# A change to a kernel

A Trainium2 kernel in Tile. Each change is traced through the code before it is run; then its result is given, and at the end why.

## The inputs

From the reference program:

~~~python
D_MODEL = 1024
BATCH = 1
SEQ = 256
DEPTH = 2
GRID_W = 64
CTX_LEN = 256
CHUNK = 128
CONV_W = 5
RMS_EPS = 1e-6
LN_EPS = 1e-5
ROPE_BASE = 10000.0
SSD_HEADS = 16
SSD_HEAD_DIM = 64
SSD_INNER = SSD_HEADS * SSD_HEAD_DIM
SSD_GROUPS = 4
SSD_STATE = 128
SSD_CONV_DIM = SSD_INNER + 2 * SSD_GROUPS * SSD_STATE
RET_HEADS = 4
RET_QK_DIM = 128
RET_V_DIM = 256
RET_QK = RET_HEADS * RET_QK_DIM
RET_V = RET_HEADS * RET_V_DIM
AB_IN_SIZES = (SSD_INNER, SSD_CONV_DIM, SSD_HEADS, RET_QK, RET_QK, RET_V, RET_V)
AB_IN = sum(AB_IN_SIZES)
AB_SPLITS = tuple(sum(AB_IN_SIZES[:i + 1]) for i in range(len(AB_IN_SIZES) - 1))
AB_OUT = SSD_INNER + RET_V
MLSTM_HEADS = 4
MLSTM_INNER = 2 * D_MODEL
MLSTM_HEAD_DIM = MLSTM_INNER // MLSTM_HEADS
QKV_BLOCK = 4
N_QKV_BLOCKS = MLSTM_INNER // QKV_BLOCK
N_GATES = 4 * MLSTM_HEADS
FFN_HIDDEN = -(-(8 * D_MODEL) // (3 * 256)) * 256
N_EVEN = (DEPTH + 1) // 2
N_ODD = DEPTH // 2
kernel_name = 'hybrid_ssd_retention_mlstm_dit'
~~~

The reference program's inputs, by name, type and shape:

~~~text
x: float32 [1, 256, 1024]
c: float32 [1, 1024]
ctx: float32 [1, 256, 1024]
c_ctx: float32 [1024]
ada_w: float32 [2, 1024, 6144]
ada_b: float32 [2, 6144]
norm_mix_w: float32 [2, 1024]
norm_ffn_w: float32 [2, 1024]
ffn_w1: float32 [2, 1024, 2816]
ffn_w3: float32 [2, 1024, 2816]
ffn_w2: float32 [2, 2816, 1024]
ab_in_w: float32 [1, 1024, 6160]
ab_conv_w: float32 [1, 5, 2048]
ab_conv_b: float32 [1, 2048]
ssd_dt_bias_f: float32 [1, 16]
ssd_dt_bias_b: float32 [1, 16]
ssd_a_log_f: float32 [1, 16]
ssd_a_log_b: float32 [1, 16]
ssd_d: float32 [1, 16]
ssd_norm_w: float32 [1, 1024]
ret_logit_f: float32 [1, 4]
ret_logit_b: float32 [1, 4]
ab_out_w: float32 [1, 2048, 1024]
ml_up_w: float32 [1, 1024, 4096]
ml_conv_w: float32 [1, 5, 2048]
ml_conv_b: float32 [1, 2048]
ml_wq: float32 [1, 512, 4, 4]
ml_wk: float32 [1, 512, 4, 4]
ml_wv: float32 [1, 512, 4, 4]
ml_gate_w: float32 [1, 6144, 16]
ml_gate_b: float32 [1, 16]
ml_norm_w: float32 [1, 2048]
ml_skip: float32 [1, 2048]
ml_down_w: float32 [1, 2048, 1024]
final_norm_w: float32 [1024]
~~~

## The kernel

This version passes the check below. Parts that the changes do not touch are left out, as marked.

~~~python
import math
from contextlib import ExitStack
import numpy as np
import concourse.bass as bass
from concourse import mybir
from concourse._compat import with_exitstack
F32 = mybir.dt.float32
F32R = mybir.dt.float32r
AF = mybir.ActivationFunctionType
ALU = mybir.AluOpType
AX = mybir.AxisListType
PSUM = bass.MemoryType.PSUM
DRAM = bass.MemoryType.DRAM
P = 128
D = 1024
KD = 8
T = 512
NCH = 4
FH = 2816
KF = 22
FPARTS = ((0, 8), (8, 16), (16, 22))
RMS_EPS = 1e-6
LN_EPS = 1e-5
NEG = -1e30
NAF = 3
def _mtile(w, cols, ks):
    return np.concatenate([w[k * P:(k + 1) * P, cols] for k in ks], axis=1)
def _cols(v):
    return np.ascontiguousarray(v.reshape(-1, P).T)
def host_pack(i):
# ... lines 31 to 96 left out
    ], axis=1)
    o["rowp"] = np.concatenate([
        a["ssd_dt_bias_f"][0], a["ssd_dt_bias_b"][0], a["ssd_a_log_f"][0], a["ssd_a_log_b"][0],
        a["ssd_d"][0], a["ret_logit_f"][0], a["ret_logit_b"][0], a["ml_gate_b"][0],
# ... lines 101 to 107 left out
        np.eye(P, dtype=np.float32), tri_u, tri_l,
# ... lines 109 to 115 left out
    cc, ss = np.cos(ang), np.sin(ang)
    o["rope"] = np.concatenate([
        np.concatenate([cc, cc], axis=0), np.concatenate([-ss, ss], axis=0)], axis=1).astype(np.float32)
    mm = np.zeros((P, 4, T), np.float32)
# ... lines 120 to 129 left out
PC = {}
# ... lines 131 to 135 left out
NPRM = _o
RC = {"dtb": 0, "alog": 32, "ssdd": 64, "retl": 80, "gb": 88}
NROW = 104
class _Bg:
    def __init__(self):
        self.gens = []
    def add(self, gen, first=False):
        self.gens.insert(0 if first else len(self.gens), gen)
    def step(self, n=1):
        for _ in range(n):
            gens, self.gens = self.gens, []
            self.gens = [g for g in gens if next(g, self) is not self] + self.gens
    def drain(self):
        while self.gens:
            self.step()
@with_exitstack
def tile_hybrid(ctx, tc, A, out, dbg=None):
    nc = tc.nc
    V, S, G, TE = nc.vector, nc.scalar, nc.gpsimd, nc.tensor
    sb = ctx.enter_context(tc.tile_pool(name="sb", bufs=1))
    psp = ctx.enter_context(tc.tile_pool(name="psp", bufs=1, space=PSUM))
    l0 = ExitStack()
    pool = [l0.enter_context(tc.tile_pool(name="l0", bufs=1))]
    dr = ctx.enter_context(tc.tile_pool(name="dr", bufs=1, space=DRAM))
    uid = [0]
    def nm(p):
        uid[0] += 1
        return f"{p}_{uid[0]}"
    def const(shape, name, dt=F32, scoped=False):
        return (pool[0] if scoped else sb).tile(list(shape), dt, tag=name, name=name, bufs=1)
    def s2(p="s2", shape=(P, 512), dt=F32):
        return sb.tile(list(shape), dt, tag="s2", name=nm(p), bufs=36)
    def s4(p, shape=(P, NCH, 256)):
        return pool[0].tile(list(shape), F32, tag="s4", name=nm(p), bufs=8)
    def small(p, shape, bufs=2, dt=F32):
        return pool[0].tile(list(shape), dt, tag="sm_" + p, name=nm(p), bufs=bufs)
    def mmps(shape=(P, 512)):
        return psp.tile(list(shape), F32, tag="mm", name=nm("mm"), bufs=4)
    def scps(shape=(P, 512)):
        return psp.tile(list(shape), F32, tag="sc", name=nm("sc"), bufs=4)
    def dump(name, ap):
        if dbg is not None and name in dbg:
            nc.sync.dma_start(out=dbg[name], in_=ap)
    def f32v(t):
        return t.bitcast(F32)
    def tt(eng, o, a, b, op):
        eng.tensor_tensor(out=o, in0=a, in1=b, op=op)
    bg = _Bg()
    ctx.enter_context(tc.manual_schedule(engines={mybir.EngineType.SP}))
    CT_, LT_, ALL = slice(0, 256), slice(256, 512), slice(0, 512)
    prm = const([P, NPRM], "prm")
    rowp = const([P, NROW], "rowp")
    cst = const([P, 4 * P], "cst")
    xt = const([P, KD, T], "xt")
# ... lines 190 to 196 left out
    V.memset(ones, 1.0)
    mhalf = const([P, 4], "mhalf")
    V.memset(mhalf, -0.5)
    epsc = const([P, 1], "epsc")
    V.memset(epsc, RMS_EPS)
    def pc(name, k, n=1):
        return prm[:, PC[name] + k:PC[name] + k + n]
    mod = [[const([P, KD, 2], f"mod{l}{c}") for c in range(6)] for l in range(2)]
    amix = [const([P, KD, 2], f"amix{l}") for l in range(2)]
    affn = [const([P, KD, 2], f"affn{l}") for l in range(2)]
    def ada_steps(l):
        order = [(k % 2, k // 2) for k in range(16)] if l == 1 else []
        order += [(c, k) for c in range(2, 6) for k in range(KD)]
        for n, (c, k) in enumerate(order, 0 if l == 1 else 2 * (KD - NAF)):
            streams = (0,) if (l == 1 and c >= 2) else (0, 1)
            raw = pool[0].tile([P, D], F32, tag="adaraw", name=nm("ada"), bufs=2)
            nc.sync.dma_start(out=raw, in_=A[f"ada{l}"][n])
            for st in streams:
                junk = pool[0].tile([P, D], mybir.dt.bfloat16, tag="adajunk", name=nm("junk"), bufs=1)
                V.scalar_tensor_tensor(out=junk, in0=raw, scalar=1.0, in1=cbc[:, st, :], op0=ALU.mult,
                                       op1=ALU.mult, accum_out=mod[l][c][:, k, st:st + 1])
            if c < 2:
                mod_fin(l, c, k, 1, len(streams))
            elif k == KD - 1:
                mod_fin(l, c, 0, KD, len(streams))
            yield (c, k)
    def ada_load(k):
        ts = []
        for i in range(2):
            t = s4("adaf", (P, 4, 256))
            src = A["adaf"][k, :, i, :] if k < NAF else A["ada0"][2 * (k - NAF) + i]
            nc.sync.dma_start(out=t, in_=src.rearrange("p (a b) -> p a b", a=4))
            ts.append(t)
        return ts
    def ada_split(k, ts, units):
        for n, (st, c) in enumerate(((0, 0), (0, 1), (1, 0), (1, 1))):
            raw = ts[c].rearrange("p a b -> p (a b)")
            to = mod[0][c][:, k, st:st + 1]
            if n < units:
                junk = pool[0].tile([P, D], mybir.dt.bfloat16, tag="adajunk", name=nm("junk"), bufs=1)
                V.scalar_tensor_tensor(out=junk, in0=raw, scalar=1.0, in1=cbc[:, st, :], op0=ALU.mult,
                                       op1=ALU.mult, accum_out=to)
            else:
                pr = pool[0].tile([P, D], F32, tag="adaraw", name=nm("ada"), bufs=2)
                tt(G, pr, raw, cbc[:, st, :], ALU.mult)
                S.activation(pr, pr, AF.Identity, accum_out=to)
    def ada_rows(ts):
        p = scps()
        for kk in range(KD):
            TE.matmul(p[0:2, 0:256], lhsT=cfeat[:, kk, :], rhs=ts[kk // 4][:, kk % 4, :], start=kk == 0,
                      stop=kk == KD - 1)
        row = s2("arow")
        S.copy(out=row[0:2, 0:256], in_=p[0:2, 0:256])
        return p, row
    def ada_cols(k, p, row):
        for c in range(2):
            TE.transpose(p[:, 256 + 2 * c:258 + 2 * c], row[0:2, c * P:(c + 1) * P], ident[0:2, 0:2])
        for c in range(2):
            mod_fin(0, c, k, 1, 2, p[:, 256 + 2 * c:258 + 2 * c].unsqueeze(1))
    def cbc_make(st):
        for i in range(2):
            p = mmps()
            TE.matmul(p, lhsT=ones[0:1, :], rhs=cbc[0:1, st, i * 512:(i + 1) * 512], start=True, stop=True)
            S.activation(cbc[:, st, i * 512:(i + 1) * 512], p, AF.Silu)
    def mod_fin(l, c, k, n, ns, src=None):
        m = mod[l][c][:, k:k + n, :ns]
        b = pc("adab", l * 48 + c * 8 + k, n).unsqueeze(2).to_broadcast([P, n, ns])
        tt(V, m, m if src is None else src, b, ALU.add)
        if c in (1, 4):
            w = pc("nmix" if c == 1 else "nffn", l * 8 + k, n).unsqueeze(2).to_broadcast([P, n, ns])
            dst = (amix if c == 1 else affn)[l][:, k:k + n, :ns]
            V.scalar_tensor_tensor(out=dst, in0=m, scalar=1.0, in1=w, op0=ALU.add, op1=ALU.mult)
    def ada_all():
        yield from ada_steps(0)
        yield from ada_steps(1)
    adagen = ada_all()
    adadone, adaquota = [0], [0.0]
    def ada(n, upto=80):
        adaquota[0] = min(adaquota[0] + n, upto)
        while adadone[0] + 1 <= adaquota[0]:
            next(adagen, None)
            adadone[0] += 1
    plan = []
    wready = []
    wpos = [0]
    wraws = []
    def wload():
        if wpos[0] >= len(plan) or len(wraws) >= 3:
            return
        raw = sb.tile([P, 1024], F32, tag="wraw", name=nm("wraw"), bufs=3)
        nc.sync.dma_start(out=raw, in_=plan[wpos[0]])
        wpos[0] += 1
        wraws.append(raw)
    def wprep():
        if not wraws:
            wload()
        if not wraws:
            return
        raw = wraws.pop(0)
        H = sb.tile([P, 1024], F32R, tag="wH", name=nm("wH"), bufs=4)
        L = sb.tile([P, 1024], F32R, tag="wL", name=nm("wL"), bufs=4)
        S.copy(out=H, in_=raw)
        tt(G if wpos[0] - len(wraws) - 1 in on_pool else V, L, raw, f32v(H), ALU.subtract)
        wready.append((H, L))
    def wnext(ahead=3):
        while len(wready) < ahead and (wraws or wpos[0] < len(plan)):
            wprep()
        while len(wraws) < 2 and wpos[0] < len(plan):
            wload()
        return wready.pop(0)
    UNITS = [("R", 0), ("R", 1), ("G", 0), ("O", 2), ("G", 1), ("R", 2), ("O", 0), ("G", 2), ("G", 3), ("R", 3),
             ("O", 1), ("O", 3)]
    DECAY = {("O", 2): 1, ("R", 2): 2, ("G", 2): 3}
    plan += [A["win"][24 + k] for k in (0, 1, 6, 7)]
    for kind, n in UNITS:
        if kind == "O":
            plan += [A["wout"][n * 4 + k] for k in range(4)]
        else:
            b = (n if kind == "G" else 4 + n) * 6
            plan += [A["win"][b + k] for k in range(2 if kind == "R" and n < 2 else 0, 6)]
    def plan_ffn(l):
        r = []
        for pi, (lo, hi) in enumerate(FPARTS):
            for m in range(lo, hi):
                r += [A["f13"][(l * KF + m) * 2], A["f13"][(l * KF + m) * 2 + 1]]
            r += [A["f2"][(l * 3 + pi) * 8 + m] for m in range(KD)]
        return r
    plan += plan_ffn(0)
    nz = len(plan) + 16
    on_pool = {nz + i for i in (-15, -13, -11, -8, -6, -3, 9, 19, 25)} | {12, 14, 15, 31, 43, 56, 70, 71, 74}
    plan += [A["wup"][m] for m in range(32)]
    plan += [A["wdn"][n] for n in range(16)]
    plan += plan_ffn(1)
    def mm3(o, pairs, first=True, last=True):
        n = len(pairs)
        for i, ((lh, ll), (rh, rl)) in enumerate(pairs):
            TE.matmul(o, lhsT=lh, rhs=rh, start=first and i == 0, stop=False)
            TE.matmul(o, lhsT=lh, rhs=rl, start=False, stop=False)
            TE.matmul(o, lhsT=ll, rhs=rh, start=False, stop=last and i == n - 1)
    def wk(w, k, n=P, o=0):
        return tuple(t[:, k * n + o:k * n + o + P] for t in w)
    def cols(hl, sl):
        return tuple(t[:, sl] for t in hl)
    def rstd_a(accs, t0, t1, scale, eps, on_s=False):
        n = t1 - t0
        p0 = scps()
        for i, a in enumerate(accs):
            for t in range(n):
                TE.matmul(p0[:, t:t + 1], lhsT=a[:, (t0 + t) * P:(t0 + t + 1) * P], rhs=ones[:, 0:1],
                          start=i == 0 and t == 0, stop=i == len(accs) - 1 and t == n - 1)
        r = sb.tile([P, 4], F32, tag="rstd", name=nm("rstd"), bufs=2)
        if on_s:
            S.activation(r[:, :n], p0[:, :n], AF.Identity, bias=epsc, scale=scale)
        else:
            V.tensor_scalar(out=r[:, :n], in0=p0[:, :n], scalar1=scale, scalar2=eps, op0=ALU.mult, op1=ALU.add)
        tt(G, r[:, :n], r[:, :n], mhalf[:, :n], ALU.pow)
        return r
    def rstd_b(r, n):
        p1 = scps()
        for t in range(n):
            TE.transpose(p1[:, t * P:(t + 1) * P], r[:, t:t + 1].to_broadcast([P, P]), ident)
        return p1
    class Acc:
        def __init__(self, eng, last=1, vfrom=0):
            self.acc, self.eng, self.last, self.vfrom, self.tail = s2("acc"), eng, last, vfrom, {}
        def add(self, m, sl):
            if m == 0:
                S.activation(self.acc[:, sl], xt[:, m, sl], AF.Square)
                return
            t = s2("sq")
            S.activation(t[:, sl], xt[:, m, sl], AF.Square)
            if m < KD - self.last:
                tt(self.eng if m < self.vfrom else V, self.acc[:, sl], self.acc[:, sl], t[:, sl], ALU.add)
            else:
                self.tail.setdefault(sl.start, []).append(t)
        def parts(self, sl):
            return [self.acc] + self.tail[sl.start]
    class Split:
        def __init__(self, packed=False):
            if packed:
                self.c, self.l = (s2("hp", (P, 2, 256), F32R) for _ in range(2))
            else:
                self.f = (s2("hH", dt=F32R), s2("hL", dt=F32R))
            self.packed = packed
        def __call__(self, sl):
            if not self.packed:
                return cols(self.f, sl)
            t, o = (self.c, 0) if sl.stop <= 256 else (self.l, 256)
            return tuple(t[:, z, sl.start - o:sl.stop - o] for z in range(2))
    def h_alloc(packed=False):
        return [Split(packed) for _ in range(KD)]
    def h_a(k, rb, am, sl):
        xn = s2("xn")
        for half, st in ((CT_, 1), (LT_, 0)):
            if sl.start <= half.start and half.stop <= sl.stop:
                o = half.start - sl.start
                V.scalar_tensor_tensor(out=xn[:, half], in0=xt[:, k, half], scalar=am[:, k, st:st + 1],
                                       in1=rb[:, o:o + 256], op0=ALU.mult, op1=ALU.mult)
        return xn
    def h_b(hk, k, xn, sh, sl):
        H, L = hk(sl)
        for half, st in ((CT_, 1), (LT_, 0)):
            if sl.start <= half.start and half.stop <= sl.stop:
                o = slice(half.start - sl.start, half.stop - sl.start)
                S.activation(H[:, o], xn[:, half], AF.Identity, bias=sh[:, k, st:st + 1])
                V.scalar_tensor_tensor(out=L[:, o], in0=xn[:, half], scalar=sh[:, k, st:st + 1], in1=f32v(H[:, o]),
                                       op0=ALU.add, op1=ALU.subtract)
    def log1p_exp_neg_abs(o, x, shape, tag):
        e, r = small(tag + "e", shape, 1), small(tag + "r", shape, 1)
        S.activation(e, x, AF.Abs)
        S.activation(e, e, AF.Exp, scale=-1.0)
        V.tensor_scalar(out=r, in0=e, scalar1=2.0, scalar2=None, op0=ALU.add)
        V.reciprocal(out=r, in_=r)
        tt(V, e, e, r, ALU.mult)
        tt(V, r, e, e, ALU.mult)
        V.tensor_scalar(out=o, in0=r, scalar1=1.0 / 15.0, scalar2=None, op0=ALU.mult)
        for c in (13, 11, 9, 7, 5, 3):
            V.scalar_tensor_tensor(out=o, in0=o, scalar=1.0 / c, in1=r, op0=ALU.add, op1=ALU.mult)
        V.scalar_tensor_tensor(out=o, in0=o, scalar=1.0, in1=e, op0=ALU.add, op1=ALU.mult)
        V.tensor_scalar(out=o, in0=o, scalar1=2.0, scalar2=None, op0=ALU.mult)
    ridx = const([P, 2, T], "ridx", scoped=True)
    rope = const([P, 2, 256], "rope", scoped=True)
    lg = const([P, 8], "lg", scoped=True)
    for k in range(KD):
        nc.sync.dma_start(out=xt[:, k, :], in_=xin[:, k, :])
    nc.scalar.dma_start(out=cfeat, in_=A["cfeat"].rearrange("p (a b) -> p a b", a=KD))
    S.activation(cfeat, cfeat, AF.Silu)
    seq = (3, 0, 4, 1, 5, 2, 6, 7)
    units = (4, 2, 3, 2, 3,)
    at, ar = {}, {}
    def ld(i):
        if i < KD:
            at[i] = ada_load(seq[i])
    def prep(i):
        if i < KD:
            if seq[i] < NAF:
                ar[i] = ada_rows(at.pop(i))
            else:
                ada_split(seq[i], at.pop(i), units[seq[i] - NAF])
    def fin(i):
        if i in ar:
            ada_cols(seq[i], *ar.pop(i))
        elif i < KD:
            for c in range(2):
                mod_fin(0, c, seq[i], 1, 2)
    nc.sync.dma_start(out=prm, in_=A["prm"])
    ld(0)
    nc.sync.dma_start(out=cst, in_=A["cst"])
    wload()
    wdt_raw = const([P, KD, 16], "wdt_raw", scoped=True)
    nc.sync.dma_start(out=wdt_raw, in_=A["wdt"].rearrange("p (a b) -> p a b", a=KD))
    ld(1)
    wload()
    ld(2)
    cbc_make(0)
    accs = Acc(V)
    for m in range(KD):
        accs.add(m, ALL)
        if m == 5:
            cbc_make(1)
    tt(V, accs.acc, accs.acc, accs.parts(ALL)[1], ALU.add)
    ra = rstd_a([accs.acc], 0, 4, 1.0 / D, RMS_EPS, True)
    wprep()
    prep(0)
    rb = rstd_b(ra, 4)
    fin(0)
    wdt = const([P, KD, 32], "wdt", F32R, scoped=True)
    S.copy(out=wdt[:, :, 0:16], in_=wdt_raw)
    tt(V, wdt[:, :, 16:32], wdt_raw, f32v(wdt)[:, :, 0:16], ALU.subtract)
    hs = h_alloc()
    w4, p4 = [], [mmps() for _ in range(4)]
    pdt = scps()
    for i, k in enumerate(seq):
        ld(i + 3)
        wload()
        if i < 4:
            if i > 0:
                wprep()
            w4.append(wready.pop(0))
        if i == 0:
            xn = h_a(k, rb, amix[0], ALL)
        h_b(hs[k], k, xn, mod[0][0], ALL)
        if i == 0:
            prep(1)
        prep(i + 2)
        TE.matmul(pdt[0:32, :], lhsT=wdt[:, k, :], rhs=hs[k](ALL)[0], start=i == 0, stop=False)
        TE.matmul(pdt[0:16, :], lhsT=wdt[:, k, 0:16], rhs=hs[k](ALL)[1], start=False, stop=i == KD - 1)
        if i + 1 < KD:
            fin(i + 1)
            xn = h_a(seq[i + 1], rb, amix[0], ALL)
        for j, w in enumerate(w4):
            for n in range(i + 1) if j == i else (i,):
                mm3(p4[j], [(wk(w, seq[n]), hs[seq[n]](ALL))], n == 0, n == KD - 1)
    nc.sync.dma_start(out=rowp, in_=A["rowp"][0].partition_broadcast(P))
    rl = rowp[:, RC["retl"]:RC["retl"] + 8]
    log1p_exp_neg_abs(lg, rl, [P, 8], "lgl")
    V.scalar_tensor_tensor(out=lg, in0=rl, scalar=0.0, in1=lg, op0=ALU.min, op1=ALU.subtract)
    ea = small("ea", [P, 32], 1)
    S.activation(ea, rowp[:, RC["alog"]:RC["alog"] + 32], AF.Exp)
    nc.sync.dma_start(out=rope, in_=A["rope"].rearrange("p (a b) -> p a b", a=2))
    nc.sync.dma_start(out=ridx, in_=A["ridx"].rearrange("p (a b) -> p a b", a=2))
    if dbg is not None and "h0" in dbg:
# ... lines 499 to 506 left out
    scr = dr.tile([NCH, 32, P], F32, tag="scr", name="scr")
    def dt_chain():
        dts = s2("dts")
        S.copy(out=dts[0:32, :], in_=pdt[0:32, :])
# ... lines 511 to 515 left out
        S.copy(out=dtt, in_=pdt2)
        tt(V, dtt[:, :, 0:16], dtt[:, :, 0:16], dtt[:, :, 16:32], ALU.add)
        dtx = small("dtx", [P, NCH, 2, 16], 1)
        tt(V, dtx, dtt[:, :, 0:16].unsqueeze(2).to_broadcast([P, NCH, 2, 16]),
           rowp[:, 0:32].rearrange("p (a b) -> p a b", a=2).unsqueeze(1).to_broadcast([P, NCH, 2, 16]), ALU.add)
        log1p_exp_neg_abs(dt, dtx, [P, NCH, 2, 16], "dtl")
        dtf = dt.rearrange("p a b c -> p (a b c)")
        V.scalar_tensor_tensor(out=dtf, in0=dtx.rearrange("p a b c -> p (a b c)"), scalar=0.0, in1=dtf,
                               op0=ALU.max, op1=ALU.add)
        ldt = small("ldt", [P, NCH, 2, 16], 1)
        V.tensor_scalar(out=ldt, in0=dt, scalar1=1e-37, scalar2=None, op0=ALU.max)
        S.activation(ldt, ldt, AF.Ln)
        la = small("la", [P, NCH, 32], 1)
        V.scalar_tensor_tensor(out=la, in0=dt.rearrange("p a b c -> p a (b c)"), scalar=-1.0,
                               in1=ea.unsqueeze(1).to_broadcast([P, NCH, 32]), op0=ALU.mult, op1=ALU.mult)
        yield
        yield
# ... lines 533 to 543 left out
        V.tensor_copy(out=cs.rearrange("p a b c -> p b a c"), in_=pcs)
        tt(V, ncs, ldt, cs, ALU.subtract)
        S.activation(ecs, cs, AF.Exp)
        S.activation(aend, ptot, AF.Exp)
        tt(V, wdec, ptot, cs, ALU.subtract)
        S.activation(wdec, wdec, AF.Exp)
        tt(V, wdec, wdec, dt, ALU.mult)
# ... lines 551 to 555 left out
        V.tensor_copy(out=rows[0:32, :], in_=prow[0:32, :])
# ... lines 557 to 566 left out
    def conv(psum, wname, bname, t):
        x = xp[xpi[0] % 2]
        xpi[0] += 1
        S.copy(out=x[:, :, 2:258], in_=psum.rearrange("p (a b) -> p a b", a=2))
        o = s2("conv", (P, 2, 256))
        S.activation(o, psum.rearrange("p (a b) -> p a b", a=2), AF.Identity, bias=pc(bname, t),
                     scale=pc(wname, t * 5 + 2))
        for k in (0, 1, 3, 4):
            V.scalar_tensor_tensor(out=o, in0=x[:, :, k:k + 256], scalar=pc(wname, t * 5 + k), in1=o,
                                   op0=ALU.mult, op1=ALU.add)
        return x, o
# ... lines 578 to 581 left out
    def slot():
        bg.step(int(next(steps, 1)))
        ada(int(next(mods, 1)), 24)
    def projA(hs):
        w = wnext()
        p = mmps()
        for sl in (CT_, LT_) if hs[0].packed else (ALL,):
            mm3(p[:, sl], [(wk(w, k), hs[k](sl)) for k in range(KD)])
        return p
    def projB(hs, evac):
        ws = [wnext(), wnext()]
        for c in range(NCH):
            p = mmps([P, 256])
            sl = slice(c * P, (c + 1) * P)
            mm3(p, [(hs[k](sl), tuple(ws[k // 4][z][:, (k % 4) * 256:(k % 4 + 1) * 256] for z in range(2)))
                    for k in range(KD)])
            evac(c, p)
            slot()
    yT = {}
    def split_psum(psum, key, scale=None):
        H, L = s2("yH", dt=F32R), s2("yL", dt=F32R)
        if scale is None:
            S.copy(out=H, in_=psum)
            tt(V, L, psum, f32v(H), ALU.subtract)
        else:
            S.activation(H, psum, AF.Copy, scale=scale)
            V.scalar_tensor_tensor(out=L, in0=psum, scalar=scale, in1=f32v(H), op0=ALU.mult, op1=ALU.subtract)
        yT[key] = (H, L)
    def to_feat(tiles, keys, scales):
        for f in range(2):
            p = scps()
            for c in range(NCH):
                TE.transpose(p[:, c * P:(c + 1) * P], tiles[:, c, f * P:(f + 1) * P], ident)
            split_psum(p, keys[f], scales[f])
    def heads(ap):
        return ap.rearrange("p (h e) -> p h e", h=4)
# ... lines 618 to 623 left out
                out=e, in_=scr[c].rearrange("(d h) t -> d h t", d=2)[:, hsl, :].partition_broadcast(P))
            for d, sg in ((0, 1), (1, -1)):
                G.affine_select(out=e[:, d], in_=e[:, d], pattern=[[0, 4], [sg, P]], compare_op=ALU.is_ge, fill=NEG,
                                base=0, channel_multiplier=-sg)
            yield
            for d in range(2):
                for h in range(4):
                    S.activation(e[:, d, h], e[:, d, h], AF.Exp, bias=ncs[:, c, d, 4 * g + h:4 * g + h + 1])
            m = s2("comb", (P, 4, P))
            tt(V, m, e[:, 0], e[:, 1], ALU.add)
            comb[(g, c)] = m
            yield
            yield
    def ssd_proj(g):
        fs = []
        for t in (8 + g, 12 + g, 2 * g, 2 * g + 1):
            _, o = conv(projA(hs), "cw", "cb", t)
            S.activation(o, o, AF.Silu)
            fs.append(o.rearrange("p a b -> p (a b)"))
            slot()
        zs = s4("zs")
        def ev(c, p):
            S.activation(zs[:, c, :], p, AF.Silu)
        projB(hs, ev)
        bg.add(ssd_scan(g, fs, zs), True)
    def ssd_scan(g, fs, zs):
        BT, CT, X0, X1 = fs
        hsl = slice(4 * g, 4 * g + 4)
        while (g, 3) not in comb:
            yield
        xtok = s4("xtok")
        for half in range(2):
            p = scps([P, 2, 256])
            for c in range(2):
                for f, X in ((0, X0), (1, X1)):
                    TE.transpose(p[:, c, f * P:(f + 1) * P], X[:, (half * 2 + c) * P:(half * 2 + c + 1) * P], ident)
            S.copy(out=xtok[:, half * 2:half * 2 + 2, :], in_=p)
        pb = scps([P, NCH, P])
        for c in range(NCH):
            TE.transpose(pb[:, c, :], BT[:, c * P:(c + 1) * P], ident)
        btok = s2("btok", (P, NCH, P))
        S.copy(out=btok, in_=pb)
        pS = scps([P, NCH, P])
        for c in range(NCH):
            TE.matmul(pS[:, c, :], lhsT=BT[:, c * P:(c + 1) * P], rhs=CT[:, c * P:(c + 1) * P], start=True, stop=True)
        sT = s2("sT", (P, NCH, P))
        S.copy(out=sT, in_=pS)
        yield
        F, B = (0, 1, 2, 3), (1, 0, 3, 2)
        vws = []
        for n in range(3):
            vw = s2("vw", (P, 2, 256))
            for d, c in ((0, F[n]), (1, B[n])):
                tt(V, heads(vw[:, d, :]), heads(xtok[:, c, :]), wdec[:, c, d, hsl].unsqueeze(2).to_broadcast([P, 4, 64]),
                   ALU.mult)
            vws.append(vw)
        for c in range(NCH):
            m = comb[(g, c)]
            tt(V, m, m, sT[:, c, :].unsqueeze(1).to_broadcast([P, 4, P]), ALU.mult)
        y = s4("yssd")
        tt(G, y.rearrange("p c (h e) -> p c h e", h=4), xtok.rearrange("p c (h e) -> p c h e", h=4),
           rowp[:, RC["ssdd"] + 4 * g:RC["ssdd"] + 4 * g + 4].unsqueeze(1).unsqueeze(3).to_broadcast([P, NCH, 4, 64]),
           ALU.mult)
        yield
        st = []
        for n in range(3):
            p = scps([P, 2, 256])
            for d, c in ((0, F[n]), (1, B[n])):
                TE.matmul(p[:, d, :], lhsT=btok[:, c, :], rhs=vws[n][:, d, :], start=True, stop=True)
            s = s2("st", (P, 2, 256))
            if n == 0:
                S.copy(out=s, in_=p)
            else:
                for d, c in ((0, F[n]), (1, B[n])):
                    tt(V, heads(s[:, d, :]), heads(st[-1][:, d, :]), aend[:, c, d, hsl].unsqueeze(2).to_broadcast([P, 4, 64]),
                       ALU.mult)
                tt(V, s, s, p, ALU.add)
            st.append(s)
        yield
        yield
        for c0, srcs in ((0, (((1, 0),), ((0, 0),))), (2, (((0, 1), (1, 2)), ((0, 2), (1, 1))))):
            nd = len(srcs[0])
            p1 = scps([P, 2, 256])
            for i in range(2):
                for h in range(4):
                    TE.matmul(p1[:, i, h * 64:(h + 1) * 64], lhsT=comb[(g, c0 + i)][:, h, :],
                              rhs=xtok[:, c0 + i, h * 64:(h + 1) * 64], start=True, stop=True)
            p2 = [scps([P, 2, 256]) for _ in range(nd)]
            for i in range(2):
                for q, (d, n) in enumerate(srcs[i]):
                    TE.matmul(p2[q][:, i, :], lhsT=CT[:, (c0 + i) * P:(c0 + i + 1) * P], rhs=st[n][:, d, :],
                              start=True, stop=True)
            yv = y[:, c0:c0 + 2, :]
            tt(V, yv, yv, p1, ALU.add)
            for q in range(nd):
                t = s2("yst", (P, 2, 256))
                for i in range(2):
                    d = srcs[i][q][0]
                    tt(V, heads(t[:, i, :]), heads(p2[q][:, i, :]),
                       ecs[:, c0 + i, d, hsl].unsqueeze(2).to_broadcast([P, 4, 64]), ALU.mult)
                tt(G, yv, yv, t, ALU.add)
            yield
        ss = small("ss", [P, NCH], 2)
        t = s2("ysq")
        for c in range(NCH):
            if c % 2 == 0:
                tt(V, y[:, c:c + 2, :], y[:, c:c + 2, :], zs[:, c:c + 2, :], ALU.mult)
            S.activation(t[:, 0:256], y[:, c, :], AF.Square, accum_out=ss[:, c:c + 1])
        V.tensor_scalar(out=ss, in0=ss, scalar1=1.0 / 256.0, scalar2=RMS_EPS, op0=ALU.mult, op1=ALU.add)
        tt(G, ss, ss, mhalf[:, :NCH], ALU.pow)
        for c in range(NCH):
            S.activation(y[:, c, :], y[:, c, :], AF.Copy, scale=ss[:, c:c + 1])
        yield
        yield
        to_feat(y, (2 * g, 2 * g + 1), (pc("ssdn", 2 * g), pc("ssdn", 2 * g + 1)))
        yield
    def ret_qk(ps):
        qk = []
        raw = s2("qkraw", (P, 2, 256))
        for n, sc in ((0, 1.0), (1, 128 ** -0.5)):
            p = ps[n]()
            t = s2("qT")
            S.activation(t[:, CT_], p[:, CT_], AF.Copy, scale=sc)
            S.activation(raw[:, n, :], p[:, LT_], AF.Copy, scale=sc)
            qk.append(t)
        sw = s2("qksw", (P, 2, 256))
        nc.sync.dma_start(out=sw[0:64], in_=raw[64:128])
        nc.sync.dma_start(out=sw[64:128], in_=raw[0:64])
        tt(G, raw, raw, rope[:, 0, :].unsqueeze(1).to_broadcast([P, 2, 256]), ALU.mult)
        tt(V, sw, sw, rope[:, 1, :].unsqueeze(1).to_broadcast([P, 2, 256]), ALU.mult)
        for n in range(2):
            tt(V, qk[n][:, LT_], raw[:, n, :], sw[:, n, :], ALU.add)
        return qk
    def ret_proj(h, pre=None):
        ready = {}
        bg.add(ret_scan(h, ready), True)
        def pa():
            p = projA(hs)
            slot()
            return p
        qk = ret_qk((pa, pa)) if pre is None else pre
        vt = s4("vt")
        gs = s4("gs")
        projB(hs, lambda c, p: S.activation(gs[:, c, :], p, AF.Silu))
        ready["qk"] = qk
        projB(hs, lambda c, p: S.copy(out=vt[:, c, :], in_=p))
        ready["vg"] = (vt, gs)
    def ret_decay(h):
        ef, eb = s2("ef"), s2("eb")
        S.activation(ef, ridx[:, 0, :], AF.Exp, scale=lg[:, h:h + 1])
        S.activation(eb, ridx[:, 1, :], AF.Exp, scale=lg[:, 4 + h:5 + h])
        tt(G, ef[:, 0:128], ef[:, 0:128], triu, ALU.mult)
        tt(G, eb[:, 384:512], eb[:, 384:512], tril, ALU.mult)
        dm = s4("dm")
        tt(G, dm[:, 0, :], ef[:, 256:512], eb[:, 128:384], ALU.add)
        tt(G, dm[:, 1, :], ef[:, 128:384], eb[:, 0:256], ALU.add)
        tt(G, dm[:, 2, 0:128], ef[:, 0:128], eb[:, 384:512], ALU.add)
        V.tensor_copy(out=dm[:, 2, 128:256], in_=ef[:, 128:256])
        V.tensor_copy(out=dm[:, 3, 0:128], in_=eb[:, 256:384])
        tt(G, dm[:, 3, 128:256], ef[:, 0:128], eb[:, 384:512], ALU.add)
        return dm
    def ret_weigh(p, dm):
        t = s2("pT", (P, 2, 256))
        tt(V, t, p, dm, ALU.mult)
        return [t[:, j, :] for j in range(2)]
    def ret_scan(h, ready):
        dm = ret_decay(h)
        yield
        while "qk" not in ready:
            yield
        q, k = ready["qk"]
        pt = []
        for jj in range(2):
            p = scps([P, 2, 256])
            for j in range(2):
                TE.matmul(p[:, j, :], lhsT=k[:, (jj * 2 + j) * P:(jj * 2 + j + 1) * P], rhs=q[:, LT_],
                          start=True, stop=True)
            pt += ret_weigh(p, dm[:, jj * 2:jj * 2 + 2, :])
        p = scps([P, 2, 256])
        for j in range(2):
            TE.matmul(p[:, j, :], lhsT=k[:, j * P:(j + 1) * P], rhs=q[:, CT_], start=True, stop=True)
        tc_ = ret_weigh(p, dm[:, 2:4, :])
        yield
        while "vg" not in ready:
            yield
        vt, gs = ready["vg"]
        mv = small("mv", [P, NCH, 2], 2)
        rs = small("rsr", [P, NCH], 2)
        y = s4("yret")
        for st in range(2):
            py = scps([P, 2, 256])
            srcs = tc_ if st == 0 else pt
            for i in range(2):
                for j, src in enumerate(srcs):
                    TE.matmul(py[:, i, :], lhsT=src[:, i * P:(i + 1) * P], rhs=vt[:, j, :], start=j == 0,
                              stop=j == len(srcs) - 1)
            sl = slice(st * 2, st * 2 + 2)
            for i in range(2):
# ... lines 822 to 824 left out
            V.tensor_scalar(out=rs[:, sl], in0=mv[:, sl, 1], scalar1=LN_EPS, scalar2=None, op0=ALU.add)
            tt(G, rs[:, sl], rs[:, sl], mhalf[:, :2], ALU.pow)
            for i in range(2):
                c = st * 2 + i
                V.scalar_tensor_tensor(out=y[:, c, :], in0=py[:, i, :], scalar=mv[:, c, 0:1], in1=gs[:, c, :],
                                       op0=ALU.subtract, op1=ALU.mult)
            for c in (st * 2, st * 2 + 1):
                S.activation(y[:, c, :], y[:, c, :], AF.Copy, scale=rs[:, c:c + 1])
            yield
        yield
        to_feat(y, (8 + 2 * h, 9 + 2 * h), (None, None))
        yield
    def upd(m, p, gate, sl):
        for half, st in ((CT_, 1), (LT_, 0)):
            if sl.start <= half.start and half.stop <= sl.stop:
                o = half.start - sl.start
                V.scalar_tensor_tensor(out=xt[:, m, half], in0=p[:, o:o + 256], scalar=gate[:, m, st:st + 1],
                                       in1=xt[:, m, half], op0=ALU.mult, op1=ALU.add)
    class NormH:
        def __init__(self, acc, am, sh, packed=False):
            self.acc, self.am, self.sh, self.h, self.r, self.rb = acc, am, sh, h_alloc(packed), {}, {}
        def a(self, sl):
            self.r[sl.start] = rstd_a(self.acc.parts(sl), sl.start // P, sl.stop // P, 1.0 / D, RMS_EPS)
        def b(self, sl):
            self.rb[sl.start] = rstd_b(self.r[sl.start], (sl.stop - sl.start) // P)
        def chunk(self, k, sl):
            if k == 0:
                self.x = h_a(0, self.rb[sl.start], self.am, sl)
            x = self.x
            if k + 1 < KD:
                self.x = h_a(k + 1, self.rb[sl.start], self.am, sl)
            h_b(self.h[k], k, x, self.sh, sl)
    def tail_tiles(ws, act, gate, acc, nrm, ms):
        def one(i, m, sl):
            p = mmps([P, 256])
            mm3(p, [(w, cols(a, sl)) for w, a in zip(ws[i], act)])
            upd(m, p, gate, sl)
            acc.add(m, sl)
# ... lines 863 to 870 left out
        for k in range(KD):
            nrm.chunk(k, CT_)
            if k < 2:
                wprep()
    def head_tiles(nrm, n):
        ws = [wnext(4 - i) for i in range(n)]
        ps = [mmps() for _ in range(n)]
        for sl in (CT_, LT_):
            for k in range(KD):
                for w, p in zip(ws, ps):
                    mm3(p[:, sl], [(wk(w, k), nrm.h[k](sl))], k == 0, k == KD - 1)
                if sl is CT_ and k == 2:
                    nrm.a(LT_)
                if sl is CT_ and k == 5:
                    nrm.b(LT_)
                    for kk in range(KD):
                        nrm.chunk(kk, LT_)
        return ps
    def out_quarter(q):
        while any(q * 4 + k not in yT for k in range(4)):
            bg.step()
        for mp in range(4 if q < 3 else 2):
            w = wnext()
            for m2 in range(2):
                m = mp * 2 + m2
                p = mmps()
                mm3(p, [(wk(w, k, 256, m2 * P), yT[q * 4 + k]) for k in range(4)])
                upd(m, p, mod[0][2], ALL)
                if q == 3:
                    acc2.add(m, ALL)
                slot()
    pre = [ret_qk((lambda: p4[2 * h], lambda: p4[2 * h + 1])) for h in range(2)]
    bg.add(dt_chain())
    for kind, n in UNITS:
        if (kind, n) in DECAY:
            bg.add(ssd_decay(DECAY[(kind, n)]))
        if (kind, n) == ("O", 3):
            bg.drain()
            acc2 = Acc(G, 1, 9)
        if kind == "G":
            ssd_proj(n)
        elif kind == "R":
            ret_proj(n, pre[n] if n < 2 else None)
        else:
            out_quarter(n)
    ada(99, 24)
    nrm = NormH(acc2, affn[0], mod[0][3])
    w2 = [wnext(), wnext()]
    tail_tiles([[wk(w2[i // 2], k, 256, (i % 2) * P) for k in range(4)] for i in range(4)],
               [yT[12 + k] for k in range(4)], mod[0][2], acc2, nrm, range(4, 8))
    dump("x1", xt.rearrange("p a b -> p (a b)"))
    def s2x(p, shape=(P, 512), dt=F32):
        return pool[0].tile(list(shape), dt, tag="s2x", name=nm(p), bufs=12)
    bm4 = bmask.rearrange("p (a b) -> p a b", b=4).unsqueeze(1).to_broadcast([P, 2, 32, 4])
    blk = s2("blk", (P, 512))
    bdc = blk[:, 0:128].rearrange("p (a b c) -> p a b c", a=16, b=2)
    gvw = blk[:, 128:384].rearrange("p (a b) -> p a b", a=16)
    ghl = []
    def build_bd(t):
        o = small("bd", [P, 2 * P + 16], 2)
        tt(G, o[:, 0:2 * P].rearrange("p (a b c) -> p a b c", a=2, c=4),
           bdc[:, t].unsqueeze(2).to_broadcast([P, 2, 32, 4]), bm4, ALU.mult)
        V.tensor_copy(out=o[:, 2 * P:], in_=gvw[:, t])
        return o
    def gate_fold():
        ada(99, 80)
        l0.close()
        pool[0] = ctx.enter_context(tc.tile_pool(name="l1", bufs=1))
        bdr = s2x("bdr")
        nc.sync.dma_start(out=bdr[:, 0:448], in_=A["bd"])
        gws = [[s2x("gw", (P, 8, 4, 16)) for _ in range(2)] for _ in range(3)]
        for n in range(3):
            for i in range(2):
                nc.sync.dma_start(out=gws[n][i].rearrange("p a b c -> p (a b c)"),
                                  in_=A["gw"][:, (2 * n + i) * 512:(2 * n + i + 1) * 512])
        g = pool[0].tile([P, 16, 32], F32R, tag="ghl", name="ghl", bufs=1)
        ghl.append(g)
        yield
        w3 = bdr[:, 0:192].rearrange("p (a b c) -> p a b c", a=16, b=3)
        qk = s2x("qk", (P, 16, 4, 4, 2))[:, :, :, :, 0]
        wq = bdr[:, 448:512].rearrange("p (a b) -> p a b", a=16)
        V.tensor_scalar(out=wq, in0=w3[:, :, 0, :], scalar1=512 ** -0.5, scalar2=None, op0=ALU.mult)
        tt(V, qk, bdr[:, 192:448].rearrange("p (a b c) -> p a b c", a=16, b=4),
           wq.unsqueeze(2).to_broadcast([P, 16, 4, 4]), ALU.mult)
        tt(V, qk[:, :, :, 0:2], qk[:, :, :, 0:2], qk[:, :, :, 2:4], ALU.add)
        tt(V, bdc[:, :, 0, :], qk[:, :, :, 0], qk[:, :, :, 1], ALU.add)
        V.tensor_copy(out=bdc[:, :, 1, :], in_=w3[:, :, 2, :])
        gxc = s2x("gxc", (P, 16, 32))[:, :, 0:16]
        for i in range(2):
            hs = slice(i * 8, i * 8 + 8)
            for n in range(3):
                x = gws[n][i]
                tt(G, x, x, w3[:, hs, n, :].unsqueeze(3).to_broadcast([P, 8, 4, 16]), ALU.mult)
                yield
            tt(G, gws[0][i], gws[0][i], gws[1][i], ALU.add)
            for x, to in ((gws[0][i], gxc), (gws[2][i], gvw)):
                tt(G, x[:, :, 0:2], x[:, :, 0:2], x[:, :, 2:4], ALU.add)
                tt(G, to[:, hs], x[:, :, 0], x[:, :, 1], ALU.add)
            yield
        S.copy(out=g[:, :, 0:16], in_=gxc)
        tt(V, g[:, :, 16:32], gxc, f32v(g)[:, :, 0:16], ALU.subtract)
    def ffn_act(p1, p3, n, lat_only):
        u = s2("u")
        S.activation(u[:, :n], p1, AF.Silu)
        tt(V, u[:, :n], u[:, :n], p3, ALU.mult)
        if lat_only:
            t = s2("uHL", (P, 2, 256), F32R)
            H, L = t[:, 0, :], t[:, 1, :]
        else:
            H, L = s2("uH", dt=F32R), s2("uL", dt=F32R)
        S.copy(out=H, in_=u[:, :n])
        tt(V, L, u[:, :n], f32v(H), ALU.subtract)
        return (H, L)
    def ffn0(nrm, acc_next, nrm_next):
        ps = head_tiles(nrm, 3)
        h2 = nrm.h
        fold = gate_fold()
        def step(pi):
            if pi < 2:
                ada(1.75, 80)
            else:
                for _ in range(2):
                    next(fold, None)
# ... lines 994 to 1023 left out
    gm = pool[0].tile([P, NCH, 16], F32, tag="gm", name="gm", bufs=1)
    def ml_post(t, p):
# ... lines 1026 to 1029 left out
        S.copy(out=xcH, in_=xc)
        tt(V, xcL, xc, f32v(xcH), ALU.subtract)
        if t % 2 == 0:
            xcl[t // 2] = s2("xcl", (P, 2, 256))
        S.activation(xcl[t // 2][:, t % 2, :], xc[:, LT_], AF.Copy, scale=pc("mlskip", t))
        b = build_bd(t)
        bH = small("bH", [P, P], 2, F32R)
        bL = small("bL", [P, P], 2, F32R)
        S.copy(out=bH, in_=b[:, 0:P])
        tt(V, bL, b[:, 0:P], f32v(bH), ALU.subtract)
        return xm, (xcH, xcL), b, (bH, bL)
    def ml_qkv(t, xm, xcp, b, bp):
        h, f = divmod(t, 4)
        if f == 0:
            vts.append(pool[0].tile([P, NCH, 512], F32, tag="v8", name=nm("v8"), bufs=4))
        for c0 in (0, 2):
# ... lines 1046 to 1050 left out
            tt(V, gm[:, c0:c0 + 2], pv[:, :, P:],
               gm[:, c0:c0 + 2] if t else rowp[:, RC["gb"]:RC["gb"] + 16].unsqueeze(1).to_broadcast([P, 2, 16]), ALU.add)
        pq = mmps([P, 256])
        mm3(pq, [(bp, cols(xcp, LT_))])
        qhl = s2("qhl", (P, 2, 256), F32R)
        S.copy(out=qhl[:, 0, :], in_=pq)
        tt(V, qhl[:, 1, :], pq, f32v(qhl)[:, 0, :], ALU.subtract)
        TE.matmul(pgate[0:32, :], lhsT=ghl[0][:, t, :], rhs=xcp[0], start=t == 0, stop=False)
        TE.matmul(pgate[0:16, :], lhsT=ghl[0][:, t, 0:16], rhs=xcp[1], start=False, stop=t == 15)
# ... lines 1060 to 1078 left out
    scr2 = dr.tile([2, 4, T], F32, tag="scr2", name="scr2")
    def gate_chain():
        gsb = s2x("gsb")
        S.copy(out=gsb[0:32, :], in_=pgate[0:32, :])
# ... lines 1083 to 1087 left out
        S.copy(out=gt, in_=pg2)
# ... lines 1089 to 1093 left out
        V.tensor_copy(out=fg, in_=gates[:, :, :, 1, :])
        lf = small("lf", [P, NCH, 2, 4], 1)
        log1p_exp_neg_abs(lf, fg, [P, NCH, 2, 4], "lfl")
        lfl, fgl = lf.rearrange("p a b c -> p (a b c)"), fg.rearrange("p a b c -> p (a b c)")
        V.scalar_tensor_tensor(out=lfl, in0=fgl, scalar=0.0, in1=lfl, op0=ALU.min, op1=ALU.subtract)
        yield
        yield
# ... lines 1101 to 1106 left out
        S.copy(out=tot, in_=pbc[:, 1])
        V.tensor_copy(out=bcum.rearrange("p a b c -> p b a c"), in_=pbc[:, 0])
# ... lines 1109 to 1113 left out
        ug = small("ug", [P, NCH, 2, 4], 1)
        tt(V, ug, gates[:, :, :, 0, :], bcum, ALU.subtract)
        yield
        pu = scps()
# ... lines 1118 to 1120 left out
        S.copy(out=us[0:8, :], in_=pu[0:8, :])
# ... lines 1122 to 1128 left out
    def ml_head(h):
# ... lines 1130 to 1133 left out
        for it in range(2):
# ... lines 1135 to 1137 left out
            for d in range(2):
                e = s2x("earg")
                V.tensor_tensor_reduce(out=e, in0=ur[d], in1=mmask[it * 2 + d], scale=-1.0, scalar=0.0,
                                       op0=ALU.add, op1=ALU.min, accum_out=negm[:, d:d + 1])
                S.activation(e, e, AF.Exp, bias=negm[:, d:d + 1], scale=-1.0)
                V.scalar_tensor_tensor(out=e, in0=e, scalar=1.0, in1=ssb[h][it], op0=ALU.mult, op1=ALU.mult,
                                       accum_out=den[:, d:d + 1])
                pm.append(e)
            rr = small("rr", [P, 2], 2)
            tt(V, rr, negm, bcum[:, 2 + it, :, h], ALU.subtract)
            S.activation(rr, rr, AF.Exp)
            S.activation(den, den, AF.Abs)
            tt(V, rr, rr, den, ALU.max)
            V.reciprocal(out=rr, in_=rr)
            S.activation(pm[0], pm[0], AF.Copy, scale=rr[:, 0:1])
            V.scalar_tensor_tensor(out=pm[1], in0=pm[1], scalar=rr[:, 1:2], in1=pm[0], op0=ALU.mult, op1=ALU.add)
            pms.append(pm[1])
# ... lines 1155 to 1165 left out
        for it in range(2):
# ... lines 1167 to 1174 left out
            V.tensor_scalar(out=rs, in0=mv[:, 1:2], scalar1=LN_EPS, scalar2=None, op0=ALU.add)
            tt(G, rs, rs, mhalf[:, 0:1], ALU.pow)
            y = s2("ymt")
            V.tensor_scalar(out=y, in0=py, scalar1=mv[:, 0:1], scalar2=rs, op0=ALU.subtract, op1=ALU.mult)
            ys.append(y)
        yield
        for f2 in range(2):
# ... lines 1182 to 1186 left out
            for ff in range(2):
# ... lines 1188 to 1193 left out
                S.copy(out=hl[:, 0, :], in_=yo)
                tt(V, hl[:, 1, :], yo, f32v(hl)[:, 0, :], ALU.subtract)
                ml[t] = (hl[:, 0, :], hl[:, 1, :])
        yield
    hl1 = [hp(LT_) for hp in hs1]
    chain = gate_chain()
    run = [ml_head(h) for h in range(4)]
    ps = []
    def ztile(t):
        w = wnext()
        p = mmps([P, 256])
        mm3(p, [(wk(w, k), hl1[k]) for k in range(KD)])
        if t in (0, 4):
            zp.append(xt[:, t:t + 4, CT_])
        if t >= 8 and t % 2 == 0:
            z2 = s2("zl", (P, 2, 256))
            zp.append(z2)
            zl[t], zl[t + 1] = z2[:, 0, :], z2[:, 1, :]
        S.activation(zl[t], p, AF.Copy, scale=0.5)
    zp = []
    def zsilu():
        for z in zp:
            for i in range(0, z.shape[1], 2):
                th = s2("th", (P, 2, 256))
                S.activation(th, z[:, i:i + 2], AF.Tanh)
                V.scalar_tensor_tensor(out=z[:, i:i + 2], in0=th, scalar=1.0, in1=z[:, i:i + 2], op0=ALU.add, op1=ALU.mult)
        zp.clear()
    def down(q, mps):
        for mp in mps:
            if q == 0:
                ps.append(mmps([P, 2, 256]))
            w = wnext()
            for m2 in range(2):
                mm3(ps[mp][:, m2, :], [(wk(w, k, 256, m2 * P), ml[q * 4 + k]) for k in range(4)], q == 0 and m2 == 0,
                    q == 3 and m2 == 1)
            for m2 in range(2 if q == 3 else 0):
                upd(mp * 2 + m2, ps[mp][:, m2, :], mod[1][2], LT_)
                acc4.add(mp * 2 + m2, LT_)
# ... lines 1232 to 1274 left out
    def projL():
        w = wnext()
        p = mmps([P, 256])
        mm3(p, [(wk(w, k), h2[k]) for k in range(KD)])
        return p
# ... lines 1280 to 1304 left out
        V.scalar_tensor_tensor(out=o, in0=xt[:, m, LT_], scalar=pc("nfin", m), in1=rb[:, :256], op0=ALU.mult,
                               op1=ALU.mult)
        nc.sync.dma_start(out=out[:, m * 256:(m + 1) * 256], in_=o)
def kernel(**inputs):
# ... lines 1309 to 1314 left out
    for name, a in packed.items():
        arrays["in_" + name] = a
        aps[name] = nc.dram_tensor("in_" + name, a.shape, F32, kind="ExternalInput").ap()
    out = nc.dram_tensor("out_0", (P, KD * 256), F32, kind="ExternalOutput").ap()
# ... lines 1319 to 1324 left out
~~~

## The check

Each version is built for the chip and then run in the instruction-level simulator with its race detector on. The run must end, and the outputs must be finite and agree with the reference within bounds. A version can fail by a data race, a semaphore race, a deadlock, NaN or inf, wrong values, a read of memory that it has not written, or a refusal by the build. The simulator fills memory that was never written with NaN and refuses most reads of bytes that still belong to an earlier tile. Tile gives a tile its slot at its first write; tiles of one tag take their slots in the order in which the code first writes them, while other ready work may be reordered; a deadlock over slots is found when the kernel is built.

## Change 1, to the kernel above

~~~diff
--- before.py
+++ after.py
@@ -349,7 +349,7 @@
             S.activation(r[:, :n], p0[:, :n], AF.Identity, bias=epsc, scale=scale)
         else:
             V.tensor_scalar(out=r[:, :n], in0=p0[:, :n], scalar1=scale, scalar2=eps, op0=ALU.mult, op1=ALU.add)
-        tt(G, r[:, :n], r[:, :n], mhalf[:, :n], ALU.pow)
+        G.tensor_scalar(out=r[:, :n], in0=r[:, :n], scalar1=1e-30, scalar2=-0.5, op0=ALU.add, op1=ALU.pow)
         return r
     def rstd_b(r, n):
         p1 = scps()
~~~

### Trace

1. The diff has one hunk, in `rstd_a`. The Pool instruction `tt(G, r[:, :n], r[:, :n], mhalf[:, :n], ALU.pow)` becomes `G.tensor_scalar(out=r[:, :n], in0=r[:, :n], scalar1=1e-30, scalar2=-0.5, op0=ALU.add, op1=ALU.pow)`. It touches the SBUF tile `r`, tag `rstd`, shape [128, 4] F32, `bufs=2`. The read of `mhalf` goes away here. No PSUM bank, pool tag, shape or handwritten semaphore changes.

2. Arithmetic. Before: r ← r ^ (-0.5), with the exponent from `V.memset(mhalf, -0.5)`. After: r ← (r + 1e-30) ^ (-0.5). Is the operand order kept? The old form has `in0=r`, `in1=mhalf`, so the base is r. In the new form op0 applies scalar1 to in0, and op1 applies scalar2 to that result. The same convention appears in the line above it: `scalar1=scale, scalar2=eps, op0=ALU.mult, op1=ALU.add` gives p0·scale + eps. The base is again r and the exponent -0.5.

3. Does 1e-30 move the value? At this point r = mean square + eps. The `on_s` path gives `AF.Identity, bias=epsc, scale=scale`, with `epsc` set to RMS_EPS = 1e-6; the other path adds `scalar2=eps`, and the printed callers pass RMS_EPS. Hence r ≥ 1e-6. Half an fp32 ulp at 1e-6 is about 5e-14, so adding 1e-30 rounds back to r exactly. 1e-30 is itself a normal fp32 number. The base stays positive, so the power yields neither NaN nor inf; at the floor it is 1000.

4. Width by call. The first printed call is `rstd_a([accs.acc], 0, 4, 1.0 / D, RMS_EPS, True)`, n = 4: columns 0 to 3 are written by `S.activation(r[:, :n], ...)`, then read and rewritten by Pool. In `NormH.a` with LT_ the slice is 256 to 512, so t0 = 2, t1 = 4, n = 2: VectorE writes columns 0 and 1 and Pool takes the same two. With CT_ it is also n = 2. Could a never-written column be read? `rstd_b(r, n)` loops `for t in range(n)` over `r[:, t:t + 1]`, so only written columns are read. The last call in the left-out tail goes through the same function, where producer and Pool share `:n`; that closes the inside of `rstd_a`.

5. Ordering. The producer is ScalarE or VectorE, then Pool, then the TensorE transposes in `rstd_b`. These are accesses to one tile, and the dependencies are traced from the instruction's operands, so the new instruction waits on the producer and the transposes wait on it. Is the in-place update a hazard? Input and output are the identical access pattern, elementwise, and each Q7 core works on its own 16 partitions, as the Trainium skill's GPSIMD page states. No core reads another core's partitions. The neighbouring Pool instructions touch other tiles or wait through the same tracking.

6. Slots. `rstd` keeps two buffers, and r's first write is still the ScalarE or VectorE instruction before the change, so slot order is unmoved. `mhalf` loses one reader. It remains used by `tt(G, ss, ss, mhalf[:, :NCH], ALU.pow)` and by others, and it lives in `sb` for the whole kernel, so nothing is freed early. No wait cycle can come from removing a read of a constant.

7. Legality. Both operands, `r` in and `r` out, are SBUF F32; PSUM, which Pool cannot reach, is not involved, since `p0` is consumed earlier by ScalarE or VectorE. The scalars are Python floats, that is fp32 immediates, and need no tile or dtype match. Is `pow` accepted on this engine? The existing lines run `ALU.pow` on G as a tensor-tensor op. In the scalar form with two ops the question stays partly open: the Trainium skill does not say which ALU ops Pool's scalar form takes. The two-op scalar form itself is printed on VectorE, for instance in `ssd_scan`, `op0=ALU.mult, op1=ALU.add`. Nothing printed forbids the Pool form, though this is weaker than a line that allows it.

8. Port contention: the old Pool instruction had two SBUF inputs and the new one has a single one. Sharing of the port pair with VectorE affects time only, and no result depends on it.

9. Weighing. Values are equal up to the pow evaluation, coverage and ordering are the same, and no memory grows. The riskiest new access is Pool's in-place scalar-form power on `r[:, :n]`; its data are closed by the producer writing the same `:n` and by eps keeping the base at 1e-6 or more. What remains is a possible build refusal of add followed by pow on Pool, which no printed line supports. The forecast is that the version passes.

Verdict before the run: it passes the check (chance of passing: 76 in 100).

### Result

The version was refused by the build.

~~~text
AssertionError: tensor_scalar on nc.gpsimd: op0=add and op1=pow must each be one of bypass, add, subtract, mult, max, min, is_equal, is_gt, is_ge, is_le, is_lt, the Pool engine's TENSOR_SCALAR op set (neuron-cc: NCC_IXCG966 "Instruction engine check failed (Pool)"; a bit-vector op pair is a Vector-engine-only form there, NCC_IBIR766). not_equal and the bit-vector ops run on nc.vector.tensor_scalar; divide, pow, mod and abs_max on neither engine's tensor_scalar
  line 1320, in kernel: tile_hybrid(tc, aps, out)
  line 458, in tile_hybrid: ra = rstd_a([accs.acc], 0, 4, 1.0 / D, RMS_EPS, True)
  line 352, in rstd_a: G.tensor_scalar(out=r[:, :n], in0=r[:, :n], scalar1=1e-30, scalar2=-0.5, op0=ALU.add, op1=ALU.pow)
~~~

## Why change 1 failed

Another version passed the same check. Against the failing version (the hunks that bear on the fault; 6 others are left out):

~~~diff
--- before.py
+++ after.py
@@ -349,7 +347,7 @@
             S.activation(r[:, :n], p0[:, :n], AF.Identity, bias=epsc, scale=scale)
         else:
             V.tensor_scalar(out=r[:, :n], in0=p0[:, :n], scalar1=scale, scalar2=eps, op0=ALU.mult, op1=ALU.add)
-        G.tensor_scalar(out=r[:, :n], in0=r[:, :n], scalar1=1e-30, scalar2=-0.5, op0=ALU.add, op1=ALU.pow)
+        tt(G, r[:, :n], r[:, :n], mhalf[:, :n], ALU.pow)
         return r
     def rstd_b(r, n):
         p1 = scps()
~~~

The message names the pair: `G.tensor_scalar(out=r[:, :n], in0=r[:, :n], scalar1=1e-30, scalar2=-0.5, op0=ALU.add, op1=ALU.pow)`. The builder asserts that both ops of a Pool `tensor_scalar` belong to a fixed set. `add` is in it and `pow` is not. The message adds that `pow` runs on neither engine's `tensor_scalar`.

The assertion is raised at the first call met, `ra = rstd_a([accs.acc], 0, 4, 1.0 / D, RMS_EPS, True)`, while the kernel is being traced. Operands, widths and values play no part: the constants -0.5 and 1e-30 would not have mattered.

The deciding rule comes from the message.

The repair's line `tt(G, r[:, :n], r[:, :n], mhalf[:, :n], ALU.pow)` puts the power back as a two-tensor Pool instruction, with the exponent from `mhalf`. That removes the refused form, so it cures the fault and does not merely silence the check. The kernel before the change used this same line and passed.

On a chip. The build refuses this version, so no program exists and nothing reaches a chip.

The trace in hindsight. Step 7 went wrong. It asked the deciding question, then settled for "Nothing printed forbids the Pool form, though this is weaker than a line that allows it", and step 9 turned that gap into a pass. The step's evidence, a two-op scalar form with mult and add on VectorE, says nothing about `pow` or about Pool.

The printed kernel pointed the other way. No printed line has `G.tensor_scalar`, and no printed `tensor_scalar` uses `pow`. In `ret_scan`, `ssd_scan` and `ml_head` a VectorE `tensor_scalar` adds the epsilon, and a separate `tt(G, ..., ALU.pow)` follows with a constant tile. In `ret_scan` and `ml_head`, where the first instruction is a lone add, an add-and-pow scalar form would have replaced both instructions; in `ssd_scan` the first already uses both its ops (mult, then add), so there a scalar pow would only have spared the read of `mhalf`. That is strong evidence rather than proof; the op set itself had to be known.

Steps 2 to 6 hold on the printed lines: the base, the rounding of 1e-30, the widths and the slots. None of them bears on the refusal. The trace named no second fault.

To carry over. When a change moves an ALU op from a two-tensor instruction to `tensor_scalar`, check that op against the set the engine accepts for that form; `pow` passing as a Pool `tensor_tensor` op does not carry over to Pool's `tensor_scalar`.
